# A change to a kernel

A Trainium2 kernel in Tile. Each change is traced through the code before it is run; then its result is given, and at the end why.

## The inputs

From the reference program:

~~~python
D_MODEL = 2048
BATCH = 1
SEQ = 256
DEPTH = 1
MIX_WIDTH = D_MODEL
ATTN_WIDTH = MIX_WIDTH // 2
CONV_WIDTH = MIX_WIDTH - ATTN_WIDTH
DIFF_HEAD_DIM = 64
DIFF_V_DIM = 2 * DIFF_HEAD_DIM
N_DIFF_HEADS = ATTN_WIDTH // DIFF_V_DIM
IN_COLS = 3 * ATTN_WIDTH + 2 * CONV_WIDTH
CONV_KERNEL = 31
D_FF = 5632
ROPE_THETA = 10000.0
Q_BLOCK = 128
RMS_EPS = 1e-6
LN_EPS = 1e-5
FFN_RESIDUAL_WEIGHT = 0.5
N_MOD = 9
POS_OFFSET_MAX = 1024
kernel_name = 'hybrid_diffattn_conformer_macaron_block'
_drawn_inputs = setup_inputs
def setup_inputs(seed: int = 0) -> dict:
    key = jax.random.key(seed)
    ks = jax.random.split(key, 32)
    f32 = jnp.float32
    D, F, L = D_MODEL, D_FF, DEPTH
    def nrm(k, shape, s):
        return jax.random.normal(k, shape, f32) * s
    gate_offset = jnp.repeat(jnp.tile(jnp.array([0.0, 0.0, 1.0], f32), 3), D)
    positions = (jnp.arange(SEQ, dtype=jnp.int32)[None, :]
                 + jax.random.randint(ks[2], (BATCH, 1), 0, POS_OFFSET_MAX, dtype=jnp.int32))
    return {
        'x': nrm(ks[0], (BATCH, SEQ, D), 1.0),
        'c': nrm(ks[1], (BATCH, D), 1.0),
        'positions': positions,
        'w_ada': nrm(ks[3], (L, D, N_MOD * D), 0.1 * D ** -0.5),
        'b_ada': nrm(ks[4], (L, N_MOD * D), 0.02) + gate_offset,
        'ffn1_norm': 1.0 + nrm(ks[5], (L, D), 0.02),
        'ffn1_w_gu': nrm(ks[6], (L, D, 2 * F), D ** -0.5),
        'ffn1_w_down': nrm(ks[7], (L, F, D), F ** -0.5),
        'mix_norm': 1.0 + nrm(ks[8], (L, D), 0.02),
        'w_in': nrm(ks[9], (L, D, IN_COLS), D ** -0.5),
        'q_norm': 1.0 + nrm(ks[10], (L, DIFF_HEAD_DIM), 0.02),
        'k_norm': 1.0 + nrm(ks[11], (L, DIFF_HEAD_DIM), 0.02),
        'lambda_q1': nrm(ks[12], (L, DIFF_HEAD_DIM), 0.1),
        'lambda_k1': nrm(ks[13], (L, DIFF_HEAD_DIM), 0.1),
        'lambda_q2': nrm(ks[14], (L, DIFF_HEAD_DIM), 0.1),
        'lambda_k2': nrm(ks[15], (L, DIFF_HEAD_DIM), 0.1),
        'subln': 1.0 + nrm(ks[16], (L, DIFF_V_DIM), 0.02),
        'conv_w': nrm(ks[17], (L, CONV_KERNEL, CONV_WIDTH), CONV_KERNEL ** -0.5),
        'conv_b': nrm(ks[18], (L, CONV_WIDTH), 0.02),
        'conv_ln_g': 1.0 + nrm(ks[19], (L, CONV_WIDTH), 0.02),
        'conv_ln_b': nrm(ks[20], (L, CONV_WIDTH), 0.02),
        'w_out': nrm(ks[21], (L, MIX_WIDTH, D), MIX_WIDTH ** -0.5),
        'ffn2_norm': 1.0 + nrm(ks[22], (L, D), 0.02),
        'ffn2_w_gu': nrm(ks[23], (L, D, 2 * F), D ** -0.5),
        'ffn2_w_down': nrm(ks[24], (L, F, D), F ** -0.5),
    }
def setup_inputs(seed=0):
    import zlib
    import numpy as np
    out = dict(_drawn_inputs(seed))
    spreads = {}
    factors = {'ffn1_norm': 5.569,
     'mix_norm': 3.45,
     'q_norm': 6.116,
     'k_norm': 6.576,
     'lambda_q2': 200.0,
     'subln': 155.055,
     'conv_b': 14.206,
     'conv_ln_g': 179.092,
     'conv_ln_b': 186.564,
     'ffn2_norm': 29.802,
     'lambda_q1': 3.284}
    for name, (base, spread) in spreads.items():
        noise = np.random.default_rng([zlib.crc32(name.encode()), seed]).standard_normal(out[name].shape)
        drawn = base * np.exp(spread * noise) if base else spread * noise
        out[name] = __import__('jax').numpy.asarray(drawn.astype(out[name].dtype))
    for name, factor in factors.items():
        out[name] = (out[name] * factor).astype(out[name].dtype)
    return out
~~~

## The kernel

This version passes the check below.

~~~python
from collections import deque
from contextlib import ExitStack, nullcontext
import numpy as np
import concourse.bass as bass
import concourse.tile as tile
from concourse import mybir
from concourse._compat import with_exitstack
F32 = mybir.dt.float32
F32R = mybir.dt.float32r
BF16 = mybir.dt.bfloat16
I32 = mybir.dt.int32
AF = mybir.ActivationFunctionType
ALU = mybir.AluOpType
AX = mybir.AxisListType
P = 128
D = 2048
S = 256
NT = 2
KT = 16
F = 5632
NCH = 22
NFT = 44
H = 8
DH = 64
CK = 31
UNITS = 3
ADA_OUT = 0.8
PRE = 3
DVE_COLS = 4
TAPS = 7
RMS_EPS = 1e-6
LN_EPS = 1e-5
LAM_INIT = 0.8 - 0.6 * float(np.exp(-0.3 * 0))
NEG = -1e30
_COLS = {}
def _cols():
    pos = 0
    for name, n in (("bada", 144), ("n1", 16), ("nm", 16), ("n2", 16), ("convw", 8 * CK), ("convb", 8),
                    ("lng", 8), ("lnb", 8), ("subln", 1), ("qn", DH), ("kn", DH), ("lam", 4 * DH),
                    ("inv", 32), ("ident", P), ("mask", P)):
        _COLS[name] = (pos, n)
        pos += n
    return pos
NCOLS = _cols()
@with_exitstack
def block_kernel(ctx: ExitStack, tc: tile.TileContext, x_in, c_in, pos_in, w_ada, small, w_gu1, w_dn1,
                 w_in, w_out, w_gu2, w_dn2, out):
    nc = tc.nc
    const = ctx.enter_context(tc.tile_pool(name="const", bufs=1))
    blkp = ctx.enter_context(tc.tile_pool(name="blkp", bufs=32))
    rawp = ctx.enter_context(tc.tile_pool(name="rawp", bufs=4))
    whp = ctx.enter_context(tc.tile_pool(name="whp", bufs=4))
    wlp = ctx.enter_context(tc.tile_pool(name="wlp", bufs=4))
    tmpp = ctx.enter_context(tc.tile_pool(name="tmpp", bufs=6))
    smp = ctx.enter_context(tc.tile_pool(name="smp", bufs=8))
    dramp = ctx.enter_context(tc.tile_pool(name="dramp", bufs=1, space=bass.MemoryType.DRAM))
    accp = ctx.enter_context(tc.tile_pool(name="accp", bufs=6, space=bass.MemoryType.PSUM))
    tpp = ctx.enter_context(tc.tile_pool(name="tpp", bufs=2, space=bass.MemoryType.PSUM))
    uid = [0]
    def nm(s):
        uid[0] += 1
        return f"{s}_{uid[0]}"
    def blk(shape, dtype=F32):
        return blkp.tile(shape, dtype, tag="blk", name=nm("blk"))
    def tmp(shape, dtype=F32):
        return tmpp.tile(shape, dtype, tag="tmp", name=nm("tmp"))
    def sm(shape, tag="sm"):
        return smp.tile(shape, F32, tag=tag, name=nm(tag))
    def acc_tile(shape=(P, 512)):
        return accp.tile(list(shape), F32, tag="acc", name=nm("acc"))
    def tp_tile(shape=(P, 512)):
        return tpp.tile(list(shape), F32, tag="tp", name=nm("tp"))
    c_bc = const.tile([P, D], F32, name="c_bc")
    c_row = [blk([1, 1024]) for _ in range(2)]
    ones_r = tmp([1, P])
    nc.gpsimd.memset(ones_r, 1.0)
    for i in range(2):
        nc.sync.dma_start(out=c_row[i], in_=c_in[:, i * 1024:(i + 1) * 1024])
        for j in range(2):
            pc = acc_tile()
            nc.tensor.matmul(pc, ones_r, c_row[i][:, j * 512:(j + 1) * 512], start=True, stop=True)
            o = (2 * i + j) * 512
            nc.scalar.activation(out=c_bc[:, o:o + 512], in_=pc, func=AF.Silu)
    cst = const.tile([P, NCOLS], F32, name="cst")
    pos_i = const.tile([P, NT], I32, name="pos_i")
    def col(name):
        p0, n = _COLS[name]
        return cst[:, p0:p0 + n]
    ident = col("ident")
    identb = const.tile([P, P], BF16, name="identb")
    maskb = const.tile([P, P], BF16, name="maskb")
    half = const.tile([P, 8], F32, name="half")
    nc.gpsimd.memset(half, -0.5)
    def rstd_of(ss, n, count, eps):
        nc.vector.tensor_scalar(out=ss, in0=ss, scalar1=1.0 / count, scalar2=eps, op0=ALU.mult, op1=ALU.add)
        nc.gpsimd.tensor_tensor(out=ss, in0=ss, in1=half[:, :n], op=ALU.pow)
    bg = deque()
    def fill(n):
        while n > 0 and bg:
            bg.popleft()()
            n -= 1
    def drain():
        while bg:
            bg.popleft()()
    ada_cols = {}
    def ada(j):
        g = j // 8
        if j % 8 == 0:
            ada_cols[g] = const.tile([P, 8], F32, name=f"ada{g}")
        raw = rawp.tile([P, D], F32, tag="raw", name=nm("raw"))
        nc.sync.dma_start(out=raw, in_=w_ada[j])
        nc.vector.tensor_tensor_reduce(out=raw, in0=raw, in1=c_bc, scale=1.0, scalar=0.0, op0=ALU.mult,
                                       op1=ALU.add, accum_out=ada_cols[g][:, j % 8:j % 8 + 1])
        if j % 2 == 1:
            p0, o = _COLS["bada"][0] + j - 1, j % 8 - 1
            nc.vector.tensor_add(out=ada_cols[g][:, o:o + 2], in0=ada_cols[g][:, o:o + 2], in1=cst[:, p0:p0 + 2])
    ada_next = [0]
    credit = [0.0]
    def ada_until(j):
        while ada_next[0] < j:
            ada(ada_next[0])
            ada_next[0] += 1
    def ada_share(r, limit):
        credit[0] += r
        while credit[0] >= 1.0:
            credit[0] -= 1.0
            if ada_next[0] < limit:
                ada(ada_next[0])
                ada_next[0] += 1
    mods = {}
    scales = const.tile([P, 3 * KT], F32, name="scales")
    def modulation(base, k, norm):
        if (base, k) not in mods:
            j = base + 2 * k
            a = ada_cols[j // 8]
            G = scales[:, base // 3 + k:base // 3 + k + 1]
            nc.vector.scalar_tensor_tensor(out=G, in0=a[:, j % 8:j % 8 + 1], scalar=1.0, in1=col(norm)[:, k:k + 1],
                                           op0=ALU.add, op1=ALU.mult)
            mods[base, k] = (G, a[:, j % 8 + 1:j % 8 + 2])
        return mods[base, k]
    def gate(base, scale):
        g = sm([P, KT], "gate")
        for i in range(2):
            nc.vector.tensor_scalar(out=g[:, 8 * i:8 * i + 8], in0=ada_cols[base // 8 + i], scalar1=scale,
                                    scalar2=None, op0=ALU.mult)
        tp = tp_tile()
        nc.tensor.transpose(tp[:KT, :P], g, ident)
        row = tmp([KT, P])
        nc.scalar.copy(out=row, in_=tp[:KT, :P])
        line = dramp.tile([KT, P], F32, name=nm("gate_line"))
        nc.sync.dma_start(out=line, in_=row)
        res = []
        for pr in range(2):
            b = blk([P, 2, 512])
            src = line[8 * pr:8 * pr + 8, :].rearrange("k p -> (k p)").partition_broadcast(P)
            nc.sync.dma_start(out=b.rearrange("p a b -> p (a b)"), in_=src)
            res += [b[:, 0, :], b[:, 1, :]]
        return res
    def w_tile(src, held=False):
        raw = rawp.tile([P, 4, 512], F32, tag="raw", name=nm("raw"))
        nc.sync.dma_start(out=raw, in_=src.rearrange("p (k n) -> p k n", k=4))
        parts = []
        for h in range(2):
            hi = blk([P, 2, 512], F32R) if held else whp.tile([P, 2, 512], F32R, tag="whi", name=nm("whi"))
            nc.scalar.copy(out=hi, in_=raw[:, 2 * h:2 * h + 2, :])
            lo = blk([P, 2, 512], F32R) if held else wlp.tile([P, 2, 512], F32R, tag="wlo", name=nm("wlo"))
            nc.vector.tensor_sub(out=lo, in0=raw[:, 2 * h:2 * h + 2, :], in1=hi.bitcast(F32))
            parts.append((hi, lo))
        return lambda j: (parts[j // 2][0][:, j % 2, :], parts[j // 2][1][:, j % 2, :])
    def mm3(acc, a, w, start, stop):
        ah, al = a
        wh, wl = w
        nc.tensor.matmul(acc, ah, wh, start=start, stop=False)
        nc.tensor.matmul(acc, ah, wl, start=False, stop=False)
        nc.tensor.matmul(acc, al, wh, start=False, stop=stop)
    def mm_tile(accs, w, act, k0, start, stop, ts=(0, 1)):
        for j in range(4):
            for t in ts:
                mm3(accs[t], act(k0 + j, t), w(j), start and j == 0, stop and j == 3)
    def split_from_psum(tp, hi, lo):
        nc.scalar.copy(out=hi, in_=tp)
        nc.vector.tensor_sub(out=lo, in0=tp, in1=hi.bitcast(F32))
    x = []
    def square_sum(n, t, dst, vec=False):
        q = tmp([P, 512])
        if vec:
            nc.vector.tensor_tensor_reduce(out=q, in0=x[n][:, t, :], in1=x[n][:, t, :], scale=1.0, scalar=0.0,
                                           op0=ALU.mult, op1=ALU.add, accum_out=dst[:, t, n:n + 1])
            return
        nc.scalar.activation(out=q, in_=x[n][:, t, :], func=AF.Square, accum_out=dst[:, t, n:n + 1])
    class Norm:
        def __init__(self, base, norm, ss_, dve_cols=2):
            self.base, self.norm, self.ss, self.dve_cols = base, norm, ss_, dve_cols
            self.r = [None] * NT
            self.hh, self.hl = [None] * 4, [None] * 4
            self.done = set()
        def rstd(self, t):
            r = sm([P, 1], "rstd")
            nc.vector.tensor_reduce(out=r, in_=self.ss[:, t, :], axis=AX.X, op=ALU.add)
            rstd_of(r, 1, D, RMS_EPS)
            self.r[t] = r
        def begin(self, kb, t, vec):
            if self.r[t] is None:
                self.rstd(t)
            if self.hh[kb] is None:
                self.hh[kb], self.hl[kb] = blk([P, 4, S], F32R), blk([P, 4, S], F32R)
            xn = tmp([P, 512])
            if vec:
                nc.vector.tensor_scalar(out=xn, in0=x[kb][:, t, :], scalar1=self.r[t], scalar2=None, op0=ALU.mult)
            else:
                nc.scalar.activation(out=xn, in_=x[kb][:, t, :], func=AF.Identity, scale=self.r[t])
            tp = tp_tile((P, 4, P))
            for j in range(4):
                nc.tensor.transpose(tp[:, j, :], xn[:, j * P:(j + 1) * P], ident)
            return tp, tmp([P, 4, P])
        def tile(self, st_, kb, t, j):
            tp, hf = st_
            G, SH = modulation(self.base, 4 * kb + j, self.norm)
            hi = self.hh[kb][:, j, t * P:(t + 1) * P]
            nc.vector.tensor_scalar(out=hf[:, j, :], in0=tp[:, j, :], scalar1=G, scalar2=SH, op0=ALU.mult,
                                    op1=ALU.add)
            nc.scalar.copy(out=hi, in_=hf[:, j, :])
            self.last = nc.vector.tensor_sub(out=self.hl[kb][:, j, t * P:(t + 1) * P], in0=hf[:, j, :],
                                             in1=hi.bitcast(F32))
        def piece(self, kb, t, fine=False):
            if (kb, t) in self.done:
                return
            self.done.add((kb, t))
            st_ = self.begin(kb, t, fine)
            if fine:
                for j in range(4):
                    self.tile(st_, kb, t, j)
                return
            tp, hf = st_
            hi = self.hh[kb][:, :, t * P:(t + 1) * P]
            lo = self.hl[kb][:, :, t * P:(t + 1) * P]
            for j in range(4):
                G, SH = modulation(self.base, 4 * kb + j, self.norm)
                if j < self.dve_cols:
                    nc.vector.tensor_scalar(out=hf[:, j, :], in0=tp[:, j, :], scalar1=G, scalar2=SH, op0=ALU.mult,
                                            op1=ALU.add)
                else:
                    nc.scalar.activation(out=hf[:, j, :], in_=tp[:, j, :], func=AF.Identity, scale=G, bias=SH)
            nc.scalar.copy(out=hi, in_=hf)
            nc.vector.tensor_sub(out=lo, in0=hf, in1=hi.bitcast(F32))
        def act(self, k, t):
            sl_ = (slice(None), k % 4, slice(t * P, (t + 1) * P))
            return self.hh[k // 4][sl_], self.hl[k // 4][sl_]
    HOLD = 3
    HOLD_DN = 2
    def ffn(st, w_gu, w_dn, gate_base, ada_a, ada_b, nxt, n_a2):
        base = st.base
        act = st.act
        parts = [None] * NCH
        last_part = [None]
        def stage_a(c, w, accs, ts):
            mm_tile(accs, w, act, 0, True, True, ts)
            if parts[c] is None:
                parts[c] = blk([P, NT, 512])
            for t in ts:
                last_part[0] = nc.scalar.copy(out=parts[c][:, t, :], in_=accs[t])
        def pieces(after=None):
            for kb in range(1, 4 if after else 3):
                if ada_next[0] >= base + 8 * kb + 8:
                    with tc.issue_after(after.ins) if after else nullcontext():
                        for t in range(NT):
                            st.piece(kb, t)
        if not st.done:
            sts = [st.begin(0, t, True) for t in range(NT)]
            accs, ws = [[acc_tile() for _ in range(NT)] for _ in range(3)], []
            for j in range(4):
                ada_until(base + 2 * j + 2)
                if j < 3:
                    ws.append(w_tile(w_gu[j, 0], True))
                for t in range(NT):
                    st.done.add((0, t))
                    st.tile(sts[t], 0, t, j)
            for j in range(4):
                for c in range(3):
                    for t in range(NT):
                        mm3(accs[c][t], act(j, t), ws[c](j), j == 0, j == 3)
            for c in range(3):
                parts[c] = blk([P, NT, 512])
                for t in range(NT):
                    nc.scalar.copy(out=parts[c][:, t, :], in_=accs[c][t])
        else:
            first = [(c, w_tile(w_gu[c, 0], c > 0), [acc_tile() for _ in range(NT)]) for c in range(3)]
            for t in range(NT):
                for c, w, accs in first:
                    stage_a(c, w, accs, (t,))
            with tc.issue_after(st.last.ins):
                ada_share(ada_a[0] * 3, ada_a[1])
        for c in range(3, NCH):
            w = w_tile(w_gu[c, 0])
            stage_a(c, w, [acc_tile() for _ in range(NT)], (0, 1))
            ada_share(ada_a[0], ada_a[1])
            pieces()
        start_of = [1] * NCH
        for c in range(3, 3 + n_a2):
            ada_until(base + 16)
            pieces(last_part[0])
            w = w_tile(w_gu[c, 1])
            accs = [acc_tile() for _ in range(NT)]
            mm_tile(accs, w, act, 4, True, True)
            for t in range(NT):
                nc.vector.tensor_add(out=parts[c][:, t, :], in0=accs[t], in1=parts[c][:, t, :])
            ada_share(ada_a[0], ada_a[1])
            start_of[c] = 2
        aT = [None] * NCH
        def finish(c, accs):
            p = parts[c]
            tp = tp_tile((P, 2, S))
            for t in range(NT):
                nc.vector.tensor_add(out=p[:, t, :], in0=accs[t], in1=p[:, t, :])
                nc.scalar.activation(out=p[:, t, :256], in_=p[:, t, :256], func=AF.Silu)
                nc.vector.tensor_mul(out=p[:, t, 256:], in0=p[:, t, :256], in1=p[:, t, 256:])
                for i in range(2):
                    nc.tensor.transpose(tp[:, i, t * P:(t + 1) * P], p[:, t, 256 + i * P:256 + (i + 1) * P], ident)
            a = blk([P, 2, 2, S], F32R)
            split_from_psum(tp, a[:, 0], a[:, 1])
            aT[c] = a
        groups = [[0, 1, 2]] + [[c] for c in range(3, NCH)]
        pend = []
        for g in groups:
            accs = {c: [acc_tile() for _ in range(NT)] for c in g}
            for pc in range(start_of[g[0]], 4):
                ada_until(base + 8 * pc + 8)
                pieces(last_part[0])
                for c in g:
                    w = w_tile(w_gu[c, pc])
                    mm_tile(accs[c], w, act, 4 * pc, pc == start_of[c], pc == 3)
                    if len(g) > 1:
                        ada_share(ada_a[0], ada_a[1])
                        pieces(last_part[0])
                    else:
                        ada_share(ada_b[0], ada_b[1])
                    if pc == start_of[c]:
                        while pend:
                            finish(*pend.pop(0))
            for c in g:
                pend.append((c, accs[c]))
        def a_act(k, t):
            a = aT[k // 2]
            return a[:, 0, k % 2, t * P:(t + 1) * P], a[:, 1, k % 2, t * P:(t + 1) * P]
        gbc = None
        def evac(n, accs, ts=(0, 1)):
            for t in ts:
                m = tmp([P, 512])
                nc.vector.tensor_mul(out=m, in0=accs[t], in1=gbc[n])
                nc.vector.tensor_add(out=x[n][:, t, :], in0=x[n][:, t, :], in1=m)
                if nxt is None:
                    nc.sync.dma_start(out=out[t * P:(t + 1) * P, n * 512:(n + 1) * 512], in_=x[n][:, t, :])
                else:
                    square_sum(n, t, nxt.ss)
        prev = None
        for n in range(4):
            accs = [acc_tile() for _ in range(NT)]
            held = []
            for pc in range(11):
                hold = n == 3 and pc >= 11 - HOLD_DN
                w = w_tile(w_dn[n, pc], hold and pc == 10)
                ada_share(ada_b[0], ada_b[1])
                if hold:
                    held.append((pc, w))
                    continue
                mm_tile(accs, w, a_act, 4 * pc, pc == 0, pc == 10)
                if pc == 0:
                    while pend:
                        finish(*pend.pop(0))
                    if prev is not None:
                        evac(*prev)
                        prev = None
                if n == 0 and pc == 6 and nxt is norm_m:
                    attention_constants()
                if n == 0 and pc == 2:
                    ada_until(gate_base + 16)
                    gbc = gate(gate_base, 0.5)
            if held:
                if nxt is not None:
                    ada_until(nxt.base + 32)
                for t in range(NT):
                    for pc, w in held:
                        mm_tile(accs, w, a_act, 4 * pc, pc == 0, pc == 10, (t,))
                    evac(n, accs, (t,))
                    if nxt is not None:
                        nxt.piece(0, t, True)
            prev = (n, accs)
    gcs = {}
    nlam = const.tile([P, 1], F32, name="nlam")
    sl = const.tile([P, 1], F32, name="sl")
    lsum = const.tile([P, 2], F32, name="lsum")
    def attention_constants():
        nc.vector.tensor_copy(out=identb, in_=ident)
        nc.vector.tensor_copy(out=maskb, in_=col("mask"))
        pos_f = const.tile([P, NT], F32, name="pos_f")
        nc.vector.tensor_copy(out=pos_f, in_=pos_i)
        ang = const.tile([P, NT, 32], F32, name="ang")
        for t in range(NT):
            nc.vector.tensor_scalar(out=ang[:, t, :], in0=col("inv"), scalar1=pos_f[:, t:t + 1], scalar2=None,
                                    op0=ALU.mult)
        trig = tmp([P, 2, NT, 32])
        two_pi = 2.0 * np.pi
        pieces, rest = [], two_pi
        for bits in (5, 13, 21):
            v = float(np.floor(rest * 2.0 ** bits) / 2.0 ** bits)
            pieces.append(v)
            rest -= v
        pieces.append(float(np.float32(rest)))
        magic = 1.5 * 2.0 ** 23
        for i, (quarter, shift) in enumerate(((0.25, np.pi / 2), (0.0, 0.0))):
            kq = tmp([P, NT, 32])
            nc.vector.tensor_scalar(out=kq, in0=ang, scalar1=1.0 / two_pi, scalar2=quarter, op0=ALU.mult, op1=ALU.add)
            nc.vector.tensor_scalar(out=kq, in0=kq, scalar1=magic, scalar2=None, op0=ALU.add)
            nc.vector.tensor_scalar(out=kq, in0=kq, scalar1=-magic, scalar2=None, op0=ALU.add)
            r = trig[:, i]
            src = ang
            for v in pieces:
                nc.vector.scalar_tensor_tensor(out=r, in0=kq, scalar=-v, in1=src, op0=ALU.mult, op1=ALU.add)
                src = r
            if shift:
                nc.vector.tensor_scalar(out=r, in0=r, scalar1=shift, scalar2=None, op0=ALU.add)
            nc.vector.tensor_scalar(out=r, in0=r, scalar1=3.1415925, scalar2=-3.1415925, op0=ALU.min, op1=ALU.max)
        nc.scalar.activation(out=trig, in_=trig, func=AF.Sin)
        for name, sc in (("qn", 0.125), ("kn", 1.0)):
            g = col(name)
            gc = const.tile([P, NT, DH], F32, name=f"gc_{name}")
            gs = const.tile([P, NT, DH], F32, name=f"gs_{name}")
            for t in range(NT):
                for h2 in range(2):
                    o = slice(32 * h2, 32 * h2 + 32)
                    r = slice(32 - 32 * h2, 64 - 32 * h2)
                    nc.vector.scalar_tensor_tensor(out=gc[:, t, o], in0=trig[:, 0, t, :], scalar=sc, in1=g[:, o],
                                                   op0=ALU.mult, op1=ALU.mult)
                    nc.vector.scalar_tensor_tensor(out=gs[:, t, o], in0=trig[:, 1, t, :], scalar=sc if h2 else -sc,
                                                   in1=g[:, r], op0=ALU.mult, op1=ALU.mult)
            gcs[name] = (gc, gs)
        lam_p = col("lam")
        for i in range(2):
            lt = tmp([P, DH])
            nc.vector.tensor_tensor_reduce(out=lt, in0=lam_p[:, 2 * i * DH:(2 * i + 1) * DH],
                                           in1=lam_p[:, (2 * i + 1) * DH:(2 * i + 2) * DH], scale=1.0, scalar=0.0,
                                           op0=ALU.mult, op1=ALU.add, accum_out=lsum[:, i:i + 1])
        nc.vector.tensor_scalar(out=sl, in0=col("subln"), scalar1=1.0 - LAM_INIT, scalar2=None, op0=ALU.mult)
    norm1 = Norm(0, "n1", sm([P, NT, 4], "ss"))
    norm_m = Norm(48, "nm", sm([P, NT, 4], "ss"), DVE_COLS)
    norm2 = Norm(96, "n2", sm([P, NT, 4], "ss"))
    for n in range(4):
        b = blk([P, NT, 512])
        nc.sync.dma_start(out=b, in_=x_in[:, n * 512:(n + 1) * 512].rearrange("(t p) n -> p t n", p=P))
        x.append(b)
        for t in range(NT):
            square_sum(n, t, norm1.ss, t == 1)
    nc.sync.dma_start(out=cst, in_=small)
    nc.sync.dma_start(out=pos_i, in_=pos_in)
    ffn(norm1, w_gu1, w_dn1, 32, (0.78, 32), (0.67, 96), norm_m, 5)
    st = norm_m
    act = st.act
    upad = [None] * 4
    ytile = [blk([P, 4, S]) for _ in range(2)]
    def conv_tap(cc, i, j):
        ct = 2 * cc + i
        y = ytile[ct // 4][:, ct % 4, :]
        p0 = _COLS["convw"][0] + ct * CK + j
        w = cst[:, p0:p0 + 1]
        u = upad[cc][:, i, j:j + S]
        if j == 0:
            b0 = _COLS["convb"][0] + ct
            nc.scalar.activation(out=y, in_=u, func=AF.Identity, scale=w, bias=cst[:, b0:b0 + 1])
        else:
            nc.vector.scalar_tensor_tensor(out=y, in0=u, scalar=w, in1=y, op0=ALU.mult, op1=ALU.add)
    def conv_chunk(cc, accs):
        tp = tp_tile((P, 2, S))
        for t in range(NT):
            sg = tmp([P, 256])
            nc.scalar.activation(out=sg, in_=accs[t][:, 256:], func=AF.Sigmoid)
            u = tmp([P, 256])
            nc.vector.tensor_mul(out=u, in0=accs[t][:, :256], in1=sg)
            for i in range(2):
                nc.tensor.transpose(tp[:, i, t * P:(t + 1) * P], u[:, i * P:(i + 1) * P], ident)
        ub = blk([P, 2, S + CK - 1])
        nc.gpsimd.memset(ub[:, :, :CK - 1], 0.0)
        nc.scalar.copy(out=ub[:, :, CK - 1:], in_=tp)
        upad[cc] = ub
        for j in range(CK):
            for i in range(2):
                bg.append(lambda i=i, j=j: conv_tap(cc, i, j))
    qT, kz, vv, rq_of = {}, {}, {}, {}
    def qk_chunk(name, g, accs):
        gc, gs = gcs["qn" if name == "q" else "kn"]
        if name == "q":
            dst = blk([P, 4, S])
            qT[g] = dst
        else:
            dst = [blk([P, 4, S]) for _ in range(2)]
            nc.gpsimd.memset(dst[0][DH:, :, :], 0.0)
            nc.gpsimd.memset(dst[1][:DH, :, :], 0.0)
            kz[g] = dst
        for t in range(NT):
            a3 = accs[t].rearrange("p (h d) -> p h d", d=DH)
            sq = tmp([P, 8, DH])
            rs = sm([P, 8], "rs8")
            for i in range(8):
                nc.scalar.activation(out=sq[:, i, :], in_=a3[:, i, :], func=AF.Square, accum_out=rs[:, i:i + 1])
            rstd_of(rs, 8, DH, RMS_EPS)
            if name == "q":
                rq_of[g, t] = rs
            A = tmp([P, 8, DH])
            nc.vector.tensor_mul(out=A, in0=a3, in1=gc[:, t, :].unsqueeze(1).to_broadcast([P, 8, DH]))
            B = tmp([P, 8, DH])
            for h2 in range(2):
                o = slice(32 * h2, 32 * h2 + 32)
                r = slice(32 - 32 * h2, 64 - 32 * h2)
                nc.vector.tensor_mul(out=B[:, :, o], in0=a3[:, :, r],
                                     in1=gs[:, t, o].unsqueeze(1).to_broadcast([P, 8, 32]))
            nc.vector.tensor_add(out=A, in0=A, in1=B)
            if name == "k":
                for i in range(8):
                    nc.scalar.activation(out=A[:, i, :], in_=A[:, i, :], func=AF.Identity, scale=rs[:, i:i + 1])
            tp = tp_tile((P, 4, P))
            Af = A.rearrange("p h d -> p (h d)")
            for i in range(4):
                nc.tensor.transpose(tp[:, i, :], Af[:, i * P:(i + 1) * P], ident)
            ts = slice(t * P, (t + 1) * P)
            if name == "q":
                nc.scalar.copy(out=dst[:, :, ts], in_=tp)
            else:
                nc.scalar.copy(out=dst[0][:DH, :, ts], in_=tp[:DH])
                nc.scalar.copy(out=dst[1][DH:, :, ts], in_=tp[DH:])
    def v_chunk(g, accs):
        v = blk([P, NT, 512])
        for t in range(NT):
            nc.scalar.copy(out=v[:, t, :], in_=accs[t])
        vv[g] = v
    mh, ml = [None] * 4, [None] * 4
    avs = {}
    aTs_of = {}
    def attn_probs(g, qb, hh_):
        nk = qb + 1
        sc = acc_tile((P, 2, S))
        for m in range(2):
            for kb in range(nk):
                o = sc[:, m, kb * P:(kb + 1) * P]
                nc.tensor.matmul(o, qT[g][:, hh_, qb * P:(qb + 1) * P], kz[g][m][:, hh_, kb * P:(kb + 1) * P],
                                 start=True, stop=kb != qb)
                if kb == qb:
                    nc.tensor.matmul(o, identb, maskb, start=False, stop=True)
        nmax = sm([P, 2], "nmax")
        nc.vector.tensor_reduce(out=nmax, in_=sc[:, :, :nk * P], axis=AX.X, op=ALU.max, negate=True)
        rq = rq_of[g, qb][:, 2 * hh_:2 * hh_ + 2]
        nc.vector.tensor_mul(out=nmax, in0=nmax, in1=rq)
        pr = tmp([P, 2, S])
        sums = sm([P, 2], "sums")
        for m in range(2):
            nc.scalar.activation(out=pr[:, m, :nk * P], in_=sc[:, m, :nk * P], func=AF.Exp, bias=nmax[:, m:m + 1],
                                 scale=rq[:, m:m + 1], accum_out=sums[:, m:m + 1])
        nc.vector.reciprocal(out=sums, in_=sums)
        nc.vector.tensor_mul(out=sums[:, 1:2], in0=sums[:, 1:2], in1=nlam)
        nc.scalar.activation(out=pr[:, 1, :nk * P], in_=pr[:, 1, :nk * P], func=AF.Identity, scale=sums[:, 1:2])
        nc.vector.scalar_tensor_tensor(out=pr[:, 0, :nk * P], in0=pr[:, 0, :nk * P], scalar=sums[:, 0:1],
                                       in1=pr[:, 1, :nk * P], op0=ALU.mult, op1=ALU.add)
        tp = tp_tile((P, 2, P))
        for kb in range(nk):
            nc.tensor.transpose(tp[:, kb, :], pr[:, 0, kb * P:(kb + 1) * P], ident)
        if hh_ == 0:
            aTs_of[g, qb] = blk([P, 4, 2, P])
        nc.scalar.copy(out=aTs_of[g, qb][:, hh_, :nk, :], in_=tp[:, :nk, :])
    def attn_av(g, qb, hh_):
        nk = qb + 1
        aTs = aTs_of[g, qb][:, hh_]
        if hh_ == 0:
            avs[(g, qb)] = acc_tile((P, 4, P))
        av = avs[(g, qb)]
        for kb in range(nk):
            nc.tensor.matmul(av[:, hh_, :], aTs[:, kb, :], vv[g][:, kb, hh_ * P:(hh_ + 1) * P],
                             start=kb == 0, stop=kb == nk - 1)
        if hh_ == 3:
            sq = tmp([P, 4, P])
            rs = sm([P, 4], "rs4")
            for i in range(4):
                nc.scalar.activation(out=sq[:, i, :], in_=av[:, i, :], func=AF.Square, accum_out=rs[:, i:i + 1])
            rstd_of(rs, 4, 2 * DH, RMS_EPS)
            on = tmp([P, 4, P])
            for i in range(4):
                nc.scalar.activation(out=on[:, i, :], in_=av[:, i, :], func=AF.Identity, scale=rs[:, i:i + 1])
            tp2 = tp_tile((P, 4, P))
            for i in range(4):
                nc.tensor.transpose(tp2[:, i, :], on[:, i, :], ident)
            if mh[g] is None:
                mh[g], ml[g] = blk([P, 4, S], F32R), blk([P, 4, S], F32R)
            ts = slice(qb * P, (qb + 1) * P)
            hi = mh[g][:, :, ts]
            nc.scalar.activation(out=hi, in_=tp2, func=AF.Identity, scale=sl)
            nc.vector.scalar_tensor_tensor(out=ml[g][:, :, ts], in0=tp2, scalar=sl, in1=hi.bitcast(F32),
                                           op0=ALU.mult, op1=ALU.subtract)
    def conv_ln():
        ones = tmp([P, 1])
        nc.gpsimd.memset(ones, 1.0 / 1024.0)
        def channel_mean(src):
            m = tp_tile((P, NT))
            for t in range(NT):
                for ct in range(8):
                    nc.tensor.matmul(m[:, t:t + 1], src[ct // 4][:, ct % 4, t * P:(t + 1) * P], ones,
                                     start=ct == 0, stop=ct == 7)
            return m
        def spread(v):
            r = tp_tile((P, S))
            for t in range(NT):
                nc.tensor.transpose(r[:, t * P:(t + 1) * P], v[:, t:t + 1].to_broadcast([P, P]), ident)
            return r
        mv = sm([P, NT], "rv")
        nc.vector.tensor_copy(out=mv, in_=channel_mean(ytile))
        mean = spread(mv)
        sqs = []
        for b in range(2):
            nc.vector.tensor_sub(out=ytile[b], in0=ytile[b], in1=mean.unsqueeze(1).to_broadcast([P, 4, S]))
            q = blk([P, 4, S])
            nc.scalar.activation(out=q, in_=ytile[b], func=AF.Square)
            sqs.append(q)
        rv = sm([P, NT], "rv")
        nc.vector.tensor_scalar(out=rv, in0=channel_mean(sqs), scalar1=LN_EPS, scalar2=None, op0=ALU.add)
        nc.gpsimd.tensor_tensor(out=rv, in0=rv, in1=half[:, :NT], op=ALU.pow)
        rs = spread(rv)
        for b in range(2):
            nc.vector.tensor_mul(out=ytile[b], in0=ytile[b], in1=rs.unsqueeze(1).to_broadcast([P, 4, S]))
            g0, b0 = _COLS["lng"][0] + 4 * b, _COLS["lnb"][0] + 4 * b
            for i in range(4):
                nc.scalar.activation(out=ytile[b][:, i, :], in_=ytile[b][:, i, :], func=AF.Silu,
                                     scale=cst[:, g0 + i:g0 + i + 1], bias=cst[:, b0 + i:b0 + i + 1])
            mh[2 + b], ml[2 + b] = blk([P, 4, S], F32R), blk([P, 4, S], F32R)
            nc.scalar.copy(out=mh[2 + b], in_=ytile[b])
            nc.vector.tensor_sub(out=ml[2 + b], in0=ytile[b], in1=mh[2 + b].bitcast(F32))
    kinds = [("q", 0), ("k", 0), ("q", 1), ("k", 1), ("v", 0), ("v", 1)]
    probs, avq = deque(), deque()
    def finish_mix(ci, accs):
        if ci < 4:
            conv_chunk(ci, accs)
            return
        kind, g = kinds[ci - 4]
        if kind == "v":
            v_chunk(g, accs)
            avq.extend((g, qb, h_) for qb in range(2) for h_ in range(4))
        else:
            qk_chunk(kind, g, accs)
            if kind == "k":
                if g == 0:
                    nc.scalar.activation(out=lsum, in_=lsum, func=AF.Exp)
                    nc.vector.tensor_sub(out=nlam, in0=lsum[:, 1:2], in1=lsum[:, 0:1])
                    nc.vector.tensor_scalar(out=nlam, in0=nlam, scalar1=-LAM_INIT, scalar2=None, op0=ALU.add)
                probs.extend((g, qb, h_) for qb in range(2) for h_ in range(4))
    pend = []
    first = [(c, w_tile(w_in[c, 0], c > 0), [acc_tile() for _ in range(NT)]) for c in range(HOLD)]
    for t in range(NT):
        for c, w, accs in first:
            mm_tile(accs, w, act, 0, True, False, (t,))
    for ci in range(10):
        p0 = 1 if ci < HOLD else 0
        accs = first[ci][2] if ci < HOLD else [acc_tile() for _ in range(NT)]
        for pc in range(p0, 4):
            for t in range(NT):
                st.piece(pc, t)
            w = w_tile(w_in[ci, pc], ci == 0 and pc <= PRE)
            mm_tile(accs, w, act, 4 * pc, pc == 0, pc == 3)
            if pc == p0:
                while pend:
                    finish_mix(*pend.pop(0))
            fill(TAPS)
            for _ in range(UNITS):
                if probs:
                    attn_probs(*probs.popleft())
                if avq:
                    attn_av(*avq.popleft())
        pend.append((ci, accs))
    while pend:
        finish_mix(*pend.pop(0))
    while probs:
        attn_probs(*probs.popleft())
    drain()
    while avq:
        attn_av(*avq.popleft())
    conv_ln()
    gbc = gate(80, 1.0)
    def m_act(k, t):
        return mh[k // 4][:, k % 4, t * P:(t + 1) * P], ml[k // 4][:, k % 4, t * P:(t + 1) * P]
    def evac_out(n, accs, ts=(0, 1)):
        for t in ts:
            m = tmp([P, 512])
            nc.vector.tensor_mul(out=m, in0=accs[t], in1=gbc[n])
            nc.vector.tensor_add(out=x[n][:, t, :], in0=x[n][:, t, :], in1=m)
            square_sum(n, t, norm2.ss)
    accs = {}
    def out_tile(n, pc, start, stop, held=False):
        w = w_tile(w_out[n, pc], held)
        if start:
            accs[n] = [acc_tile() for _ in range(NT)]
        if held:
            return w
        mm_tile(accs[n], w, m_act, 4 * pc, start, stop)
        ada_share(ADA_OUT, 112)
    for pc in range(4):
        for n in range(3):
            out_tile(n, pc, pc == 0, pc == 3)
    held = []
    out_tile(3, 0, True, False)
    for pc in range(1, 4):
        held.append((pc, out_tile(3, pc, False, False, True)))
    for n in range(3):
        evac_out(n, accs[n])
    ada_until(104)
    for t in range(NT):
        for pc, w in held:
            mm_tile(accs[3], w, m_act, 4 * pc, False, pc == 3, (t,))
        evac_out(3, accs[3], (t,))
        norm2.piece(0, t, True)
    ffn(norm2, w_gu2, w_dn2, 128, (0.78, 128), (0.5, 144), None, 3)
def _f(a):
    return np.ascontiguousarray(a)
def _layout(inputs):
    g = {k: np.asarray(v) for k, v in inputs.items()}
    def cols(v, n):
        return v.reshape(n, P).T
    order = []
    for sh, sc, gt in ((0, 1, 2), (3, 4, 5), (6, 7, 8)):
        for k in range(KT):
            order += [(sc, k), (sh, k)]
        order += [(gt, k) for k in range(KT)]
    rows = [m * KT + k for m, k in order]
    w_ada = g["w_ada"][0].T.reshape(144, P, D)[rows]
    b_ada = g["b_ada"][0].reshape(144, P)[rows].T
    def rep(v):
        return np.broadcast_to(v.reshape(1, -1), (P, v.size))
    inv = (10000.0 ** (-np.arange(0, DH, 2, dtype=np.float64) / DH)).astype(np.float32)
    mask = np.where(np.arange(P)[None, :] <= np.arange(P)[:, None], 0.0, NEG).astype(np.float32)
    conv_w = g["conv_w"][0].T.reshape(8, P, CK).transpose(1, 0, 2).reshape(P, 8 * CK)
    parts = {
        "bada": b_ada, "n1": cols(g["ffn1_norm"][0], 16), "nm": cols(g["mix_norm"][0], 16),
        "n2": cols(g["ffn2_norm"][0], 16), "convw": conv_w, "convb": cols(g["conv_b"][0], 8),
        "lng": cols(g["conv_ln_g"][0], 8), "lnb": cols(g["conv_ln_b"][0], 8), "subln": cols(g["subln"][0], 1),
        "qn": rep(g["q_norm"][0]), "kn": rep(g["k_norm"][0]),
        "lam": rep(np.concatenate([g["lambda_q1"][0], g["lambda_k1"][0], g["lambda_q2"][0], g["lambda_k2"][0]])),
        "inv": rep(inv), "ident": np.eye(P, dtype=np.float32), "mask": mask,
    }
    small = np.concatenate([parts[n] for n in _COLS], axis=1)
    def tiles(w, cols_list):
        k = w.shape[0]
        w4 = w.reshape(k // 512, 4, P, -1)
        res = np.empty((len(cols_list), k // 512, P, 4, 512), w.dtype)
        for i, cl in enumerate(cols_list):
            o = 0
            for a, b in cl:
                res[i, :, :, :, o:o + b - a] = w4[..., a:b].transpose(0, 2, 1, 3)
                o += b - a
        return res.reshape(len(cols_list), k // 512, P, 2048)
    gu = [[(256 * c, 256 * c + 256), (F + 256 * c, F + 256 * c + 256)] for c in range(NCH)]
    dn = [[(512 * n, 512 * n + 512)] for n in range(4)]
    wi = [[(3072 + 256 * c, 3328 + 256 * c), (4096 + 256 * c, 4352 + 256 * c)] for c in range(4)]
    for m, hg in ((0, 0), (1, 0), (0, 1), (1, 1), (2, 0), (2, 1)):
        wi.append([(1024 * m + 512 * hg, 1024 * m + 512 * hg + 512)])
    return {
        "x": _f(g["x"][0]), "c": _f(g["c"]), "positions": _f(g["positions"][0].reshape(NT, P).T),
        "w_ada": _f(w_ada), "small": _f(small),
        "w_gu1": tiles(g["ffn1_w_gu"][0], gu), "w_dn1": tiles(g["ffn1_w_down"][0], dn),
        "w_in": tiles(g["w_in"][0], wi), "w_out": tiles(g["w_out"][0], dn),
        "w_gu2": tiles(g["ffn2_w_gu"][0], gu), "w_dn2": tiles(g["ffn2_w_down"][0], dn),
    }
def kernel(**inputs):
    import concourse.bacc as bacc
    from concourse.bass_utils import run_bass_kernel_spmd
    nc = bacc.Bacc("TRN2", target_bir_lowering=False, num_devices=1, dynamic_dma_scratch_size=1024)
    arrays, args = {}, []
    for name, a in _layout(inputs).items():
        arrays[f"in_{name}_dram"] = a
        args.append(nc.dram_tensor(f"in_{name}_dram", a.shape, mybir.dt.from_np(a.dtype), kind="ExternalInput").ap())
    o = nc.dram_tensor("out_0_dram", (S, D), F32, kind="ExternalOutput").ap()
    with tile.TileContext(nc) as tc:
        block_kernel(tc, *args, o)
    r = run_bass_kernel_spmd(nc, [arrays], core_ids=[0])
    return r.results[0]["out_0_dram"].reshape(1, S, D)
~~~

## The check

Each version is built for the chip and then run in the instruction-level simulator with its race detector on. The run must end, and the outputs must be finite and agree with the reference within bounds. A version can fail by a data race, a semaphore race, a deadlock, NaN or inf, wrong values, a read of memory that it has not written, or a refusal by the build. The simulator fills memory that was never written with NaN and refuses most reads of bytes that still belong to an earlier tile. Tile gives a tile its slot at its first write; tiles of one tag take their slots in the order in which the code first writes them, while other ready work may be reordered; a deadlock over slots is found when the kernel is built.

## Change 1, to the kernel above

~~~diff
--- before.py
+++ after.py
@@ -27,6 +27,7 @@
 ADA_OUT = 0.8
 PRE = 3
 DVE_COLS = 4
+EXT = (1,) * 10 + (2,) * 8
 TAPS = 7
 RMS_EPS = 1e-6
 LN_EPS = 1e-5
@@ -156,27 +157,30 @@
             nc.sync.dma_start(out=b.rearrange("p a b -> p (a b)"), in_=src)
             res += [b[:, 0, :], b[:, 1, :]]
         return res
-    def w_tile(src, held=False):
+    def w_tile(src, held=False, ks=(0, 4)):
+        k0, n = ks[0], ks[1] - ks[0]
         raw = rawp.tile([P, 4, 512], F32, tag="raw", name=nm("raw"))
-        nc.sync.dma_start(out=raw, in_=src.rearrange("p (k n) -> p k n", k=4))
-        parts = []
-        for h in range(2):
+        nc.sync.dma_start(out=raw[:, :n, :], in_=src.rearrange("p (k n) -> p k n", k=4)[:, k0:k0 + n, :])
+        views = {}
+        for h in range(0, n, 2):
+            m = min(2, n - h)
             hi = blk([P, 2, 512], F32R) if held else whp.tile([P, 2, 512], F32R, tag="whi", name=nm("whi"))
-            nc.scalar.copy(out=hi, in_=raw[:, 2 * h:2 * h + 2, :])
+            nc.scalar.copy(out=hi[:, :m, :], in_=raw[:, h:h + m, :])
             lo = blk([P, 2, 512], F32R) if held else wlp.tile([P, 2, 512], F32R, tag="wlo", name=nm("wlo"))
-            nc.vector.tensor_sub(out=lo, in0=raw[:, 2 * h:2 * h + 2, :], in1=hi.bitcast(F32))
-            parts.append((hi, lo))
-        return lambda j: (parts[j // 2][0][:, j % 2, :], parts[j // 2][1][:, j % 2, :])
+            nc.vector.tensor_sub(out=lo[:, :m, :], in0=raw[:, h:h + m, :], in1=hi[:, :m, :].bitcast(F32))
+            for j in range(m):
+                views[k0 + h + j] = (hi[:, j, :], lo[:, j, :])
+        return lambda j: views[j]
     def mm3(acc, a, w, start, stop):
         ah, al = a
         wh, wl = w
         nc.tensor.matmul(acc, ah, wh, start=start, stop=False)
         nc.tensor.matmul(acc, ah, wl, start=False, stop=False)
         nc.tensor.matmul(acc, al, wh, start=False, stop=stop)
-    def mm_tile(accs, w, act, k0, start, stop, ts=(0, 1)):
-        for j in range(4):
+    def mm_tile(accs, w, act, k0, start, stop, ts=(0, 1), ks=(0, 4)):
+        for j in range(*ks):
             for t in ts:
-                mm3(accs[t], act(k0 + j, t), w(j), start and j == 0, stop and j == 3)
+                mm3(accs[t], act(k0 + j, t), w(j), start and j == ks[0], stop and j == ks[1] - 1)
     def split_from_psum(tp, hi, lo):
         nc.scalar.copy(out=hi, in_=tp)
         nc.vector.tensor_sub(out=lo, in0=tp, in1=hi.bitcast(F32))
@@ -253,8 +257,8 @@
         act = st.act
         parts = [None] * NCH
         last_part = [None]
-        def stage_a(c, w, accs, ts):
-            mm_tile(accs, w, act, 0, True, True, ts)
+        def stage_a(c, w, accs, ts, n=4):
+            mm_tile(accs, w, act, 0, True, True, ts, (0, n))
             if parts[c] is None:
                 parts[c] = blk([P, NT, 512])
             for t in ts:
@@ -265,24 +269,23 @@
                     with tc.issue_after(after.ins) if after else nullcontext():
                         for t in range(NT):
                             st.piece(kb, t)
+        begun = 4 * bool(st.done)
+        ext = [4] * NCH
         if not st.done:
             sts = [st.begin(0, t, True) for t in range(NT)]
-            accs, ws = [[acc_tile() for _ in range(NT)] for _ in range(3)], []
-            for j in range(4):
-                ada_until(base + 2 * j + 2)
-                if j < 3:
-                    ws.append(w_tile(w_gu[j, 0], True))
-                for t in range(NT):
-                    st.done.add((0, t))
-                    st.tile(sts[t], 0, t, j)
-            for j in range(4):
-                for c in range(3):
+            for c in range(NCH):
+                want = EXT[c] if c < len(EXT) else 4
+                while begun < want:
+                    ada_until(base + 2 * begun + 2)
                     for t in range(NT):
-                        mm3(accs[c][t], act(j, t), ws[c](j), j == 0, j == 3)
-            for c in range(3):
-                parts[c] = blk([P, NT, 512])
-                for t in range(NT):
-                    nc.scalar.copy(out=parts[c][:, t, :], in_=accs[c][t])
+                        st.done.add((0, t))
+                        st.tile(sts[t], 0, t, begun)
+                    begun += 1
+                ext[c] = want
+                w = w_tile(w_gu[c, 0], False, (0, want))
+                stage_a(c, w, [acc_tile() for _ in range(NT)], (0, 1), want)
+                ada_share(ada_a[0] * want / 4, ada_a[1])
+                pieces()
         else:
             first = [(c, w_tile(w_gu[c, 0], c > 0), [acc_tile() for _ in range(NT)]) for c in range(3)]
             for t in range(NT):
@@ -290,18 +293,23 @@
                     stage_a(c, w, accs, (t,))
             with tc.issue_after(st.last.ins):
                 ada_share(ada_a[0] * 3, ada_a[1])
-        for c in range(3, NCH):
-            w = w_tile(w_gu[c, 0])
-            stage_a(c, w, [acc_tile() for _ in range(NT)], (0, 1))
-            ada_share(ada_a[0], ada_a[1])
-            pieces()
-        start_of = [1] * NCH
+            for c in range(3, NCH):
+                w = w_tile(w_gu[c, 0])
+                stage_a(c, w, [acc_tile() for _ in range(NT)], (0, 1))
+                ada_share(ada_a[0], ada_a[1])
+                pieces()
+        def segments(c, first, last):
+            left = [(0, (ext[c], 4))] if first == 0 and ext[c] < 4 else []
+            return left + [(pc, (0, 4)) for pc in range(max(first, 1), last)]
+        start_of = [0] * NCH
         for c in range(3, 3 + n_a2):
             ada_until(base + 16)
             pieces(last_part[0])
-            w = w_tile(w_gu[c, 1])
             accs = [acc_tile() for _ in range(NT)]
-            mm_tile(accs, w, act, 4, True, True)
+            seg = segments(c, 0, 2)
+            for i, (pc, ks) in enumerate(seg):
+                w = w_tile(w_gu[c, pc], False, ks)
+                mm_tile(accs, w, act, 4 * pc, i == 0, i == len(seg) - 1, (0, 1), ks)
             for t in range(NT):
                 nc.vector.tensor_add(out=parts[c][:, t, :], in0=accs[t], in1=parts[c][:, t, :])
             ada_share(ada_a[0], ada_a[1])
@@ -323,18 +331,18 @@
         pend = []
         for g in groups:
             accs = {c: [acc_tile() for _ in range(NT)] for c in g}
-            for pc in range(start_of[g[0]], 4):
+            for i, (pc, ks) in enumerate(segments(g[0], start_of[g[0]], 4)):
                 ada_until(base + 8 * pc + 8)
                 pieces(last_part[0])
                 for c in g:
-                    w = w_tile(w_gu[c, pc])
-                    mm_tile(accs[c], w, act, 4 * pc, pc == start_of[c], pc == 3)
+                    w = w_tile(w_gu[c, pc], False, ks)
+                    mm_tile(accs[c], w, act, 4 * pc, i == 0, pc == 3, (0, 1), ks)
                     if len(g) > 1:
                         ada_share(ada_a[0], ada_a[1])
                         pieces(last_part[0])
                     else:
                         ada_share(ada_b[0], ada_b[1])
-                    if pc == start_of[c]:
+                    if i == 0:
                         while pend:
                             finish(*pend.pop(0))
             for c in g:
~~~

### Trace

1. The diff, in order.
- `EXT = (1,) * 10 + (2,) * 8`: the k-tiles of block 0 that columns 0–9 (one) and 10–17 (two) consume at first; columns 18–21 take 4.
- `w_tile(..., ks)`: loads `raw[:, :n, :]`, splits in chunks of at most two k-tiles, returns `views`; tags raw, whi, wlo (or blk when held).
- `mm_tile(..., ks)`: j range, start and stop follow `ks`.
- `stage_a(..., n)`: first pass over j in 0..n-1.
- The first-FFN branch: held weights go; a 22-column loop interleaves `st.tile` with `stage_a`; the `range(3, NCH)` loop moves into the else branch.
- `segments` and `start_of = [0] * NCH`: leftover k-tiles of block 0 are taken up later.
- The `n_a2` loop and the group loop run over segments with `ks`.

2. `w_tile`. For ks=(0,1): n=1, h=0, m=1; raw column 0 written by the DMA, hi and lo written in `[:, :1, :]`, views={0}. For ks=(1,4): n=3; h=0 gives m=2 with views 1 and 2; h=2 gives m=1 with view 3, read from raw index 2, which the DMA wrote from source k=3. For (2,4): views 2 and 3. For (0,4): as before. Does any read reach an unwritten half of hi or lo? The subtract reads `hi[:, :m, :]` and the views name only written j. Closed. The operands are SBUF on ScalarE, VectorE and TensorE; `.bitcast(F32)` of a slice keeps 4-byte elements.

3. `mm_tile` with start and stop. Column 0: `stage_a` has ks=(0,1), start at j=0 and stop at j=0, three matmuls, then the copy into `parts`. The leftover segment has ks=(1,4), start at j==1 when i==0. For group columns the stop is at `pc == 3`, j==3. For columns 3–7 in the `n_a2` loop, segments(c,0,2) = [(0,(1,4)),(1,(0,4))]: start on i=0, stop on i=1. Each PSUM group sets its start once and each acc tile is one bank. The Trainium skill's PSUM page says the first matmul of a group clears the bits over its bank, which these flags keep. Sum over k: 1 + 3 + 4 + 8 tiles = 16 for column 0; columns 3–7 get start_of 2, then segments(c,2,4) = pc 2 and 3. No k-tile is missed or doubled.

4. The interleaved modulation. `sts` takes both "tp" slots (bufs=2) and holds them until begun reaches 4 at c=18. Can `pieces()` in the loop request a third tp tile? It needs ada_next >= 16 for kb=1. Column 0: `ada_until(2)`; credit grows by 0.78/4 = 0.195 over ten columns, 1.95 in all, so ada_next is about 3. At c=10, `ada_until(4)`; eight columns at 0.39 add about 3. At c=18, `ada_until(8)`; four columns at 0.78 add about 3. ada_next stays near 11, under 16. No third tp tile appears before the two are finished. The two hf tiles plus xn fit tmp's six slots. Does column 10 read j=1 before it is tiled? want=2 triggers `st.tile(..., 1)` first. Closed.

5. Slots of tag "blk": `bufs=32`, and each `blk(...)` here takes one slot. Which blks are live while FFN1's first pass ends? `x` holds 4, still needed by `evac`. `norm1.hh[0]`, `hl[0]` hold 2. `stage_a` runs for all 22 columns, each with `parts[c] = blk([P, NT, 512])`: 22. Sum 28. The c_row tiles are dead after c_bc. The `ytile` blocks get slots at first write, after this FFN.

6. The `n_a2` loop, c=3: `ada_until(16)`, then `pieces(last_part[0])` writes kb=1: 2 more, 30. Columns 3–7 write only acc tiles and add into existing parts. Group [0,1,2] follows: segments(0,0,4) = [(0,(1,4)), (1,(0,4)), (2,(0,4)), (3,(0,4))]. At pc=2, `ada_until(24)` and `pieces` make kb=2 if it is not there already: 32 live. The pool is full.

7. kb=3 needs two more blks: `self.hh[kb], self.hl[kb] = blk(...), blk(...)`. At pc=3 of the group, `ada_until(32)` forces `pieces` to emit it at the latest. Which live block can be released for it? In the earlier code every k-tile of block 0 was consumed by the end of the first pass, so hh[0] and hl[0] had no later reader and gave back two slots: 22 + 4 + 6 = 32 exactly. In the changed code block 0 still has readers: columns 8 and 9 read k=1..3 and columns 10–17 read k=2..3, through segments (0,(1,4)) or (0,(2,4)) in their own groups. These groups come after group [0,1,2].

8. Could another tile free up first? parts[0..2] are released only through `finish`, which adds the accs that stop at pc==3. Those matmuls read `act(12..15, t)`, that is hh[3]. `pend` is empty at group 0, so no earlier `finish` has run. hh[1] and hh[2] are read at pc=1 and pc=2 by all later groups. x is needed to the end. Thus 34 are demanded of 32 with no releasable pair.

9. Could reordering help, by running columns 8–17's block-0 segments early? Those accumulate in acc tiles, and "acc" has 6 slots. The group-0 tiles hold all six until pc=3 completes, which needs hh[3]. Same-tag slots are first written in code order, so columns 8 and later cannot obtain accs before that. `finish` of column 8 would need hh[3] too. The cycle closes: hh[3] waits on hh[0]'s release, that on columns up to 17, those on acc slots of group 0, those on hh[3].

10. Remaining: FFN2 enters with `st.done` set, so ext stays 4, segments drops pc 0, and start_of=0 maps to first=1. Columns 3–5 get [(1,(0,4))]. Same shape as before; no new fault there.

11. Weighing: weight slices, flags and tp usage hold. The blk slot demand of 34 against 32 is met on every schedule in the first FFN, before any value is produced. The forecast is a slot deadlock found when the kernel is built.

Verdict before the run: it deadlocks (chance of passing: 4 in 100).

### Result

The version deadlocked.

~~~text
DeadlockException: Deadlock detected!
Tile blk_332_1514 (needed by I-1532, InstTensorCopy from kernel.py::248) is waiting for a slot of tag 'blk' of pool 'blkp' (bufs=32); all of that tag's slots are held by blk_102_387, blk_109_413, blk_115_436, blk_11_116, blk_122_463, blk_128_486, blk_134_509, blk_141_535, blk_147_558, blk_14_122, blk_156_615, blk_164_654, blk_173_697, blk_17_128, blk_182_740, blk_189_764, blk_190_765, blk_20_134, blk_24_146, blk_25_147, blk_301_1349, blk_302_1350, blk_40_197, blk_46_214, blk_52_231, blk_58_248, blk_64_265, blk_70_282, blk_77_302, blk_83_319, blk_89_336, blk_95_353.
Tile whi_351_1618 (needed by I-1619, InstTensorCopy from kernel.py::168) is waiting for a slot of tag 'whi' of pool 'whp' (bufs=4); all of that tag's slots are held by whi_341_1550, whi_343_1554, whi_346_1584, whi_348_1588.
Tile raw_381_1802 (needed by I-1803, InstDMACopy from kernel.py::112) is waiting for a slot of tag 'raw' of pool 'rawp' (bufs=4); all of that tag's slots are held by raw_350_1616, raw_357_1652, raw_369_1732, raw_376_1768.
If the tiles on a line above must be live at the same time, raise bufs= for their tag or give some of them another tag.
  line 782, in kernel: with tile.TileContext(nc) as tc:
~~~

## Trying a fix

Steps 5 to 9 found it: the 32 slots of 'blk' hold 4 x, 22 parts and the operand pairs of blocks 0, 1 and 2, while blk_332_1514, likely hh[3], waits. Columns 8 to 17 must consume block 0 before group 0, so the n_a2 loop has to cover 3 to 17.

~~~diff
--- before.py
+++ after.py
@@ -461,5 +461,5 @@
     nc.sync.dma_start(out=cst, in_=small)
     nc.sync.dma_start(out=pos_i, in_=pos_in)
-    ffn(norm1, w_gu1, w_dn1, 32, (0.78, 32), (0.67, 96), norm_m, 5)
+    ffn(norm1, w_gu1, w_dn1, 32, (0.78, 32), (0.8, 96), norm_m, 15)
     st = norm_m
     act = st.act
~~~

With n_a2 = 15, block 0's last readers are group 0's first segments; block 3 follows when ada_next reaches 32 in pc 1, inside 32 slots. The new risk is gate(80, 1.0), which needs ada_next = 96: single groups now give 42 shares and the down pass 44. At 0.67 that ends at 89; 0.8 gives 68.8 credits for the 64 needed. Remaining doubt: a fault hidden behind the build failure. Chance of passing: 88 in 100.

The patched version passed the check.

The pass bears out the count; the patched version was not run on a chip. The patch cures the fault and keeps `EXT`, at the price of ten more partial passes before group 0. "has to cover 3 to 17" is too strong: a shorter `EXT` would also cut the late readers. No run tested 0.8 alone; `ada_until(96)` before `gate(80, 1.0)` would state that need outright.

## Why change 1 failed

The code's lifetimes and Tile's slot rule decide it: a first write into a full tag waits until a holder has had its last reader. Before the change the first pass consumed all four k-tiles of block 0 in every column, so its pair was free long before block 3 was first written. No later group had to run first. After the change, columns 8 to 17 still read block 0 in their own groups, and those groups cannot get their "acc" tiles before group 0 has read block 3.

On a chip. The build stops while the instructions are being ordered, so no program exists and nothing reaches a chip.

The trace in hindsight. Steps 7 to 9 decided it, and the holder list fits the 28, 30 and 32 counts of steps 5 and 6. The question in step 9, whether reordering could free a pair, is settled by the deadlock. The try calls blk_332_1514 only likely hh[3], but the names settle it: after blk_302, block 2's two pieces take 6 names, the three `w_tile` calls of pc 2 take 15, and the `ada` calls of pc 2 and of `ada_until(32)` take 3 and 5, so 332 is the next name and goes to hh[3].

One number in step 4 is off: "eight columns at 0.39 add about 3". The 0.95 credit left after column 9 plus 3.12 makes 4.07, so four are added, `ada_next` is already 8 at column 18, and `ada_until(8)` does nothing. The total of 11 stands, and so does the conclusion that no third tp tile appears.

Step 8 says too much of hh[1]: columns 3–7 consumed block 1 in the `n_a2` loop, so after group 0 only the groups from column 8 on still read it, which keeps it live all the same. The patched version passed, so the check finds no second fault left in it.

To carry over. When a change postpones reads of a shared operand to later loop trips, recount the slots of its tag at each later first write of a tile of that tag, and check that the late readers do not themselves wait for that tile, or for slots held by work that waits for it.
